# A change to a kernel

A Trainium2 kernel in Tile. Each change is traced through the code before it is run; then its result is given, and at the end why.

## The inputs

From the reference program:

~~~python
D_MODEL = 1024
BATCH = 1
SEQ = 1024
DEPTH = 1
DEC_BATCH = 8
DEC_SEQ = 4
PAST_LEN = 8192
PAGE_SIZE = 128
D_LRU = D_MODEL // 2
LRU_BLOCKS = 8
LRU_BW = D_LRU // LRU_BLOCKS
CONV_W = 4
LRU_C = 8.0
D_RWKV = D_MODEL - D_LRU
RWKV_HEAD = 64
RWKV_HEADS = D_RWKV // RWKV_HEAD
R_DECAY = 64
R_ICLR = 64
R_GATE = 128
D_MIX = D_LRU + D_RWKV
RWKV_PROJ_W = 3 * D_RWKV + R_DECAY + R_ICLR + R_GATE
IN_W = 2 * D_LRU + RWKV_PROJ_W
D_FF = 256 * ((8 * D_MODEL // 3 + 255) // 256)
N_MOD = 9
NORM_EPS = 1e-6
GN_EPS = 64e-5
L2_EPS = 1e-12
kernel_name = "hybrid_rglru_rwkv7_adaln_step"
~~~

The reference program's inputs, by name, type and shape:

~~~text
x_prompt: float32 [1, 1024, 1024]
x_sample: float32 [8, 4, 1024]
c_prompt: float32 [1, 1024]
c_sample: float32 [8, 1024]
state_lru_conv: float32 [1, 8, 3, 512]
state_lru_h: float32 [1, 8, 512]
state_rwkv_shift: float32 [1, 8, 1792]
state_rwkv_wkv: float32 [1, 8, 8, 64, 64]
w_ada: float32 [1, 1024, 9216]
b_ada: float32 [1, 9216]
ffn1_norm: float32 [1, 1024]
ffn1_w_gate: float32 [1, 1024, 2816]
ffn1_w_up: float32 [1, 1024, 2816]
ffn1_w_down: float32 [1, 2816, 1024]
mix_norm: float32 [1, 1024]
w_in: float32 [1, 1024, 2816]
w_out: float32 [1, 1024, 1024]
lru_conv_w: float32 [1, 4, 512]
lru_conv_b: float32 [1, 512]
lru_wx: float32 [1, 8, 64, 64]
lru_bx: float32 [1, 512]
lru_wa: float32 [1, 8, 64, 64]
lru_ba: float32 [1, 512]
lru_lambda: float32 [1, 512]
rwkv_mu: float32 [1, 1792]
rwkv_w0: float32 [1, 512]
rwkv_w2: float32 [1, 64, 512]
rwkv_a0: float32 [1, 512]
rwkv_a2: float32 [1, 64, 512]
rwkv_g2: float32 [1, 128, 512]
rwkv_k_k: float32 [1, 512]
rwkv_k_a: float32 [1, 512]
rwkv_r_k: float32 [1, 8, 64]
rwkv_ln_w: float32 [1, 512]
rwkv_ln_b: float32 [1, 512]
ffn2_norm: float32 [1, 1024]
ffn2_w_gate: float32 [1, 1024, 2816]
ffn2_w_up: float32 [1, 1024, 2816]
ffn2_w_down: float32 [1, 2816, 1024]
final_norm: float32 [1024]
~~~

## The kernel

This version passes the check below. Parts that the changes do not touch are left out, as marked.

~~~python
import numpy as np
from contextlib import ExitStack, contextmanager
import concourse.bass as bass
import concourse.tile as tile
from concourse import mybir
F32 = mybir.dt.float32
F32R = mybir.dt.float32r
AF = mybir.ActivationFunctionType
ALU = mybir.AluOpType
PSUM = bass.MemoryType.PSUM
D, NP, NB, TS = 1024, 1024, 8, 4
T = NP + NB * TS
KD = D // 128
DFF = 2816
NH = DFF // 128
CH = [(0, 384), (384, 384), (768, 288)]
PL = NP - 768
NORM_EPS = 1e-6
GROUPS = [(0, 3), (3, 4)] + [(g, g + 3) for g in range(4, 22, 3)]
DL = 0.6065306597126334
CL = 64
NC = NP // CL
GN_EPS = 64e-5
L2_EPS = 1e-12
V_N1, V_NM, V_N2, V_NF = 72, 80, 88, 96
V_CW, V_CB, V_BX, V_BA, V_LAM = 104, 120, 124, 128, 132
V_MU, V_W0, V_A0, V_KK, V_KA, V_RK, V_LNW, V_LNB = 136, 150, 154, 158, 162, 166, 170, 174
def trunk(tc, a):
    nc = tc.nc
    es = ExitStack()
    const = es.enter_context(tc.tile_pool(name="const", bufs=1, reuse_waits="tile"))
    PL_, m = {}, {}
    def split(raw, hi, lo):
        nc.scalar.activation(hi, raw, AF.Copy)
        nc.vector.tensor_tensor(lo, raw, hi.bitcast(F32), op=ALU.subtract)
    def weight(src):
        r = PL_["w"].tile([128, 1024], F32, "wr", "wr")
        nc.sync.dma_start(r if len(src.shape) == 2 else r.rearrange("p (k o) -> p k o", k=src.shape[1]), src)
        h = PL_["w"].tile([128, 1024], F32R, "wh", "wh")
        l = PL_["w"].tile([128, 1024], F32R, "wl", "wl")
        split(r, h, l)
        return h, l
    def mm3(ps, parts):
        n = len(parts)
        for i, (wh, wl, xh, xl) in enumerate(parts):
            nc.tensor.matmul(ps, wh, xl, start=(i == 0), stop=False)
            nc.tensor.matmul(ps, wl, xh, start=False, stop=False)
            nc.tensor.matmul(ps, wh, xh, start=False, stop=(i == n - 1))
    class Pool:
        def __init__(self, pool, bufs):
            self.pool, self.bufs = pool, bufs
        def tile(self, shape, dt, tag, name):
            return self.pool.tile(shape, dt, tag=tag, name=name, bufs=self.bufs[tag])
    def opened(ph, name, bufs, **kw):
        return Pool(ph.enter_context(tc.tile_pool(name=name, bufs=1, **kw, reuse_waits="tile")), bufs)
    P = opened(es, "ps", {"mm": 3, "q": 2, "wu": 2, "py": 1}, space=PSUM)
    fn = [0]
    def F(shape, name):
        fn[0] += 1
        return P.tile(shape, F32, tag=("mm", "q", "wu", "mm", "q", "wu", "mm")[fn[0] % 7], name=name)
    def MM(shape, name):
        return P.tile(shape, F32, tag="mm", name=name)
    def PY(shape, name):
        return P.tile(shape, F32, tag="py", name=name)
    vec = const.tile([128, 178], F32, name="vec")
    nc.sync.dma_start(vec, a["vec"])
    cT = const.tile([128, KD, 32], F32, name="cT")
    nc.vector.memset(cT, 0.0)
    ctr = const.tile([128, KD, 9], F32, name="ctr")
    nc.sync.dma_start(ctr, a["cT"])
    nc.scalar.activation(cT[:, :, 0:9], ctr, AF.Silu)
    ones = const.tile([128, 1], F32, name="ones")
    nc.vector.memset(ones, 1.0 / D)
    ident = const.tile([128, 128], F32, name="ident")
    from concourse.masks import make_identity
    make_identity(nc, ident)
    eps = const.tile([128, 1], F32, name="eps")
    nc.vector.memset(eps, NORM_EPS)
    hp = es.enter_context(tc.tile_pool(name="hp", bufs=1, reuse_waits="tile"))
    PL_["mc"] = es.enter_context(tc.tile_pool(name="mc", bufs=1, side="right", reuse_waits="tile"))
    mod = const.tile([128, 72, 9], F32, name="mod")
    E = const.tile([128, 9], F32, name="E")
    nc.vector.tensor_tensor(E, ident[:, 0:9], ident[:, 32:41], op=ALU.add)
    nc.vector.tensor_tensor(E, E, ident[:, 64:73], op=ALU.add)
    nc.vector.tensor_tensor(E, E, ident[:, 96:105], op=ALU.add)
    def ada(b, ps_, sp):
        t0, st = (b, KD) if b < KD else (2 * b, 1)
        ps = ps_([128, 256], "adaps")
        for hf in range(2):
            w = PL_["w"].tile([128, 1024], F32, "wr", "wa").rearrange("p (q o) -> p q o", q=4)
            nc.sync.dma_start(w, a["w_ada"][b, hf])
            for q in range(4):
                nc.tensor.matmul(ps[32 * q:32 * q + 32, :], cT[:, 4 * hf + q, :], w[:, q, :],
                                 start=(hf == 0), stop=(hf == 1), tile_position=(0, 32 * q))
            if hf == 0:
                yield
        r = sp.tile([128, 256], F32, tag="adar", name="adar")
        nc.scalar.activation(r, ps, AF.Copy)
        pt = ps_([128, 2, 9], "adat")
        for j in range(2):
            nc.tensor.matmul(pt[:, j, :], r[:, 128 * j:128 * j + 128], E, start=True, stop=True)
        e = t0 + st + 1
        nc.vector.tensor_tensor(mod[:, t0:e:st, :], pt, vec[:, t0:e:st].unsqueeze(2).to_broadcast([128, 2, 9]), op=ALU.add)
        yield
    def coeff(s, i, k, gcol):
        nc.vector.scalar_tensor_tensor(s[:, k, :], mod[:, 8 * i + k, :], 1.0,
                                       vec[:, gcol + k:gcol + k + 1].to_broadcast([128, 9]), op0=ALU.add, op1=ALU.mult)
    def rstd_of(ci, ps_, sp):
        c, n = CH[ci]
        b = n // 4
        acc = sp.tile([128, n], F32, tag="acc", name="nacc")
        for k in range(KD):
            if k == 0:
                nc.scalar.activation(acc, x[:, 0, c:c + n], AF.Square)
            else:
                sq = sp.tile([128, n], F32, tag="sq", name="nsq")
                nc.scalar.activation(sq, x[:, k, c:c + n], AF.Square)
                nc.vector.tensor_tensor(acc, acc, sq, op=ALU.add)
        ps = ps_([b, 4], "nps")
        for s in range(4):
            nc.tensor.matmul(ps[:, s:s + 1], acc[:, b * s:b * s + b], ones, start=(s == 0), stop=(s == 3))
        rn = sp.tile([128, 4], F32, tag="rn", name="rn")
        nc.scalar.activation(rn[0:b], ps, AF.Sqrt, bias=eps[0:b])
        nc.vector.reciprocal(rn[0:b], rn[0:b])
        pb = ps_([128, n], "npb")
        for s in range(4):
            nc.tensor.matmul(pb[:, b * s:b * s + b], rn[0:b, s:s + 1].to_broadcast([b, 128]), ident[0:b, 0:b], start=True, stop=True)
        rs = sp.tile([128, n], F32, tag="rs", name="nrs")
        nc.scalar.activation(rs, pb, AF.Copy)
        return rs
    def norm(k, ci, rs, sc, i_sh, h, sp):
        c, n = CH[ci]
        np_ = n if ci < 2 else PL
        t = sp.tile([128, n], F32, tag="t", name="nt")
        sh = mod[:, 8 * i_sh + k, :]
        nc.vector.scalar_tensor_tensor(t[:, 0:np_], x[:, k, c:c + np_], sc[:, k, 0:1], rs[:, 0:np_],
                                       op0=ALU.mult, op1=ALU.mult)
        hi, lo = h[ci][0][:, k, 0:np_], h[ci][1][:, k, 0:np_]
        nc.scalar.activation(hi, t[:, 0:np_], AF.Identity, bias=sh[:, 0:1])
        nc.vector.scalar_tensor_tensor(lo, t[:, 0:np_], sh[:, 0:1], hi.bitcast(F32), op0=ALU.add, op1=ALU.subtract)
    def norm_samples(rs, sc, i_sh, h, sp):
        t = sp.tile([128, KD, 32], F32, tag="t", name="nts")
        tk = t.rearrange("p k (b s) -> p k b s", b=NB)
        xs = x[:, :, NP:T]
        nc.vector.tensor_tensor(t, xs, rs[:, PL:PL + 32].unsqueeze(1).to_broadcast([128, KD, 32]), op=ALU.mult)
        nc.vector.tensor_tensor(tk, tk, sc[:, :, 1:9].unsqueeze(3).to_broadcast([128, KD, NB, TS]), op=ALU.mult)
        nc.vector.tensor_tensor(tk, tk, mod[:, 8 * i_sh:8 * i_sh + 8, 1:9].unsqueeze(3).to_broadcast([128, KD, NB, TS]), op=ALU.add)
        split(t, h[2][0][:, :, PL:PL + 32], h[2][1][:, :, PL:PL + 32])
    def acc_x(ps, ci, ob, g, gs):
        c, n = CH[ci]
        np_ = n if ci < 2 else PL
        nc.vector.scalar_tensor_tensor(x[:, ob, c:c + np_], ps[:, 0:np_], g[:, ob, 0:1], x[:, ob, c:c + np_],
                                       op0=ALU.mult, op1=ALU.add)
        if np_ < n:
            nc.vector.tensor_tensor(sacc[:, ob, :], ps[:, np_:n], sacc[:, ob, :], op=ALU.add)
    sacc = const.tile([128, KD, 32], F32, name="sacc")
    def add_samples(g):
        sv = sacc.rearrange("p k (b s) -> p k b s", b=NB)
        nc.vector.tensor_tensor(sv, sv, g[:, :, 1:9].unsqueeze(3).to_broadcast([128, KD, NB, TS]), op=ALU.mult)
        nc.vector.tensor_tensor(x[:, :, NP:T], x[:, :, NP:T], sacc, op=ALU.add)
    def ffn(pre, h, gc, sp, hid, done, bg=iter(())):
        nc.vector.memset(sacc, 0.0)
        for g0, g1 in GROUPS:
            ms = list(range(g0, g1))
            hid_t = []
            for m in ms:
                wg = weight(a[pre + "_w_gate"][m])
                next(bg, None)
                wu = weight(a[pre + "_w_up"][m])
                next(bg, None)
                fh = hid.tile([128, T], F32R, tag="fh", name="fh")
                fl = hid.tile([128, T], F32R, tag="fl", name="fl")
                hid_t.append((fh, fl))
                for ci, (c, n) in enumerate(CH):
                    pg = F([128, n], "pg")
                    pu = F([128, n], "pu")
                    for ps, w in ((pg, wg), (pu, wu)):
                        mm3(ps, [(w[0][:, 128 * k:128 * k + 128], w[1][:, 128 * k:128 * k + 128],
                                  h[ci][0][:, k], h[ci][1][:, k]) for k in range(KD)])
                    sg = sp.tile([128, n], F32, tag="t", name="sg")
                    nc.scalar.activation(sg, pg, AF.Silu)
                    hf = sp.tile([128, n], F32, tag="t", name="hf")
                    nc.vector.tensor_tensor(hf, pu, sg, op=ALU.mult)
                    split(hf, fh[:, c:c + n], fl[:, c:c + n])
            wd = []
            for m in ms:
                wd.append(weight(a[pre + "_w_down"][m]))
                next(bg, None)
            last = g1 == NH
            for ci, (c, n) in enumerate(CH):
                for ob in range(KD):
                    ps = F([128, n], "pd")
                    mm3(ps, [(wd[j][0][:, 128 * ob:128 * ob + 128], wd[j][1][:, 128 * ob:128 * ob + 128],
                              hid_t[j][0][:, c:c + n], hid_t[j][1][:, c:c + n]) for j in range(len(ms))])
                    acc_x(ps, ci, ob, gc, None)
                if last and ci == 2:
                    add_samples(gc)
                if last:
                    done(ci)
    dram = es.enter_context(tc.tile_pool(name="dram", bufs=1, space=bass.MemoryType.DRAM))
    RW = 2304
    dC = [dram.tile([NP, RW], F32, name=f"dc{h}") for h in range(2)]
    MN = (256, 0)
    OV = (0, 2048)
    O2, OT, OG = 1024, 1536, 1792
    dKs = dram.tile([2, 2, 32, 2, 192], F32, name="dks")
    dM = dram.tile([4, NC, 128, 64], F32, name="dm")
    dGs = dram.tile([2, 2, 32, 2, 128], F32, name="dgs")
    dAs = dram.tile([128, 4, 2, 32], F32, name="das")
    dBV = dram.tile([2, 64, 2, 2, T], F32, name="dbv")
    dY = dram.tile([4, 128, T], F32, name="dy")
    dT1 = dram.tile([4, NC, 2, 32, 32], F32, name="dt1")
    def rows(h, off, n):
        return dC[h][:, off:off + n].rearrange("(c s) f -> s c f", s=CL)
    def smp(ap, w=TS):
        return ap.rearrange("p (b s) -> p b s", s=w)
    def chk(ap, w=CL):
        return ap.rearrange("p (c s) -> p c s", s=w)
    def mixer_consts():
        m = {}
        g2 = PL_['mc'].tile([128, 512], F32, name="g2w")
        nc.sync.dma_start(g2, a["g2"])
        m["g2"] = g2
        for n, sh in (("cmask", [128, 128]), ("smask", [32, 64]), ("bmask", [128, NB]), ("shiftT", [128, 14, NB]),
                      ("convT", [128, 4, NB, 3]), ("h0T", [128, 4, NB])):
            m[n] = PL_['mc'].tile(sh, F32, name=n)
            nc.sync.dma_start(m[n], a[n])
        bo = PL_['mc'].tile([128, 128], F32, name="bo")
        nc.vector.memset(bo, 0.0)
        nc.vector.memset(bo[0:64, 0:64], 1.0)
        nc.vector.memset(bo[64:128, 64:128], 1.0)
        m["bo"] = bo
        hv = PL_['mc'].tile([128, 178], F32, name="hv")
        nc.vector.tensor_scalar(hv, vec, 0.5, None, op0=ALU.mult)
        m["hv"] = hv
        om = PL_['mc'].tile([128, 14], F32, name="om")
        nc.vector.tensor_scalar(om, vec[:, V_MU:V_MU + 14], -1.0, 1.0, op0=ALU.mult, op1=ALU.add)
        m["om"] = om
        oka = PL_['mc'].tile([128, 4], F32, name="oka")
        nc.vector.tensor_scalar(oka, hv[:, V_KA:V_KA + 4], -1.0, 1.0, op0=ALU.mult, op1=ALU.add)
        m["oka"] = oka
        m["shO"] = PL_['mc'].tile([128, 14, 9], F32, name="shO")
        m["cvO"] = PL_['mc'].tile([128, 4, 9, 3], F32, name="cvO")
        m["hO"] = PL_['mc'].tile([128, 4, 9], F32, name="hO")
        m["pc"] = PL_['mc'].tile([128, NC, 4], F32, name="pc")
        m["pcs"] = PL_['mc'].tile([128, 4, NB], F32, name="pcs")
        e2 = PL_['mc'].tile([128, 1], F32, name="gneps")
        nc.vector.memset(e2, GN_EPS)
        m["gneps"] = e2
        lam = vec[:, V_LAM:V_LAM + 4]
        t = [PL_['mc'].tile([128, 4], F32, name=f"spt{i}") for i in range(5)]
        nc.scalar.activation(t[0], lam, AF.Abs)
        nc.scalar.activation(t[0], t[0], AF.Exp, scale=-1.0)
        nc.vector.tensor_scalar(t[1], t[0], 2.0, None, op0=ALU.add)
        nc.vector.reciprocal(t[1], t[1])
        nc.vector.tensor_tensor(t[1], t[0], t[1], op=ALU.mult)
        nc.vector.tensor_tensor(t[2], t[1], t[1], op=ALU.mult)
        nc.vector.memset(t[3], 1.0 / 21)
        for d in range(19, 0, -2):
            nc.vector.tensor_tensor(t[3], t[3], t[2], op=ALU.mult)
            nc.vector.tensor_scalar(t[3], t[3], 1.0 / d, None, op0=ALU.add)
        nc.vector.tensor_tensor(t[3], t[3], t[1], op=ALU.mult)
        nc.vector.tensor_scalar(t[4], lam, -1.0, 0.0, op0=ALU.mult, op1=ALU.max)
        nc.vector.scalar_tensor_tensor(t[4], t[3], 2.0, t[4], op0=ALU.mult, op1=ALU.add)
        m["sp4"] = PL_['mc'].tile([128, 4], F32, name="sp4")
        m["nsp8"] = PL_['mc'].tile([128, 4], F32, name="nsp8")
        nc.vector.tensor_scalar(m["sp4"], t[4], 4.0, None, op0=ALU.mult)
        nc.vector.tensor_scalar(m["nsp8"], t[4], -8.0, None, op0=ALU.mult)
        m["wg"] = []
        for n in ("lru_wx", "lru_wa"):
            w = PL_['mc'].tile([128, 4, 128], F32, name=n)
            nc.vector.memset(w, 0.0)
            for p in range(2):
                nc.sync.dma_start(w[64 * p:64 * p + 64, :, 64 * p:64 * p + 64],
                                  a[n].rearrange("(f p) i j -> p i f j", p=2)[p])
            m["wg"].append(w)
        return m
    def proj(*tis):
        W = [weight(a["w_in"][ti]) for ti in tis]
        for ci, (c, n) in enumerate(CH):
            for j, w in enumerate(W):
                ps = MM([128, n], "pj") if len(W) == 1 else F([128, n], "pj")
                mm3(ps, [(w[0][:, 128 * k:128 * k + 128], w[1][:, 128 * k:128 * k + 128],
                          h2[ci][0][:, k], h2[ci][1][:, k]) for k in range(KD)])
                yield (ci, c, n, ps) if len(W) == 1 else (j, ci, c, n, ps)
    def evac_pad(R, pad, ps, ci, c, n):
        w = pad + TS
        o_ = pad + NP
        if ci < 2:
            nc.scalar.activation(R[:, pad + c:pad + c + n], ps, AF.Copy)
        else:
            nc.scalar.activation(R[:, pad + c:pad + NP], ps[:, 0:PL], AF.Copy)
            nc.scalar.activation(smp(R[:, o_:o_ + NB * w], w)[:, :, pad:w], smp(ps[:, PL:n]), AF.Copy)
    class Shifted:
        def __init__(self, mi):
            self.mi = mi
            self.xs = S("xs")
        def put(self, ci, c, n, ps):
            mi, xs = self.mi, self.xs
            mu = vec[:, V_MU + mi:V_MU + mi + 1]
            add = lambda o, p: nc.vector.scalar_tensor_tensor(o, p, mu, o, op0=ALU.mult, op1=ALU.add)
            np_ = n if ci < 2 else PL
            nc.scalar.activation(xs[:, c:c + n], ps, AF.Copy, scale=m["om"][:, mi:mi + 1])
            add(xs[:, c + 1:c + np_], ps[:, 0:np_ - 1])
            if ci > 0:
                add(xs[:, c:c + 1], self.edge)
            if ci < 2:
                self.edge = PL_["sm_"].tile([128, 1], F32, tag="edge", name="edge", bufs=4)
                nc.vector.tensor_copy(self.edge, ps[:, n - 1:n])
            else:
                sv, pv = smp(xs[:, NP:T]), smp(ps[:, PL:n])
                add(sv[:, :, 1:4], pv[:, :, 0:3])
# ... lines 313 to 315 left out
        def end(self):
            return self.xs
    def shifted(mi, wi):
        s = Shifted(mi)
        for p in proj(wi):
            s.put(*p)
        return s.end()
    qn = [0]
    def Q(shape, name):
        qn[0] += 1
        return P.tile(shape, F32, tag=("q", "wu")[qn[0] % 2], name=name)
    def gram(src, X, incl, swap):
        for c0 in range(0, NC, 8):
            pg = Q([128, 8, CL], "pgm")
            for c in range(8):
                t0 = CL * (c0 + c)
                for par in range(2):
                    v, o = slice(64 * par, 64 * par + 64), 64 * (par ^ swap)
                    nc.tensor.matmul(pg[o:o + 64, c], src[v, t0:t0 + CL], X[v, t0:t0 + CL], start=True, stop=True,
                                     tile_position=(64 * par, o))
            gm = PL_['sm_'].tile([128, 8, CL], F32, tag="gm", name="gm")
            nc.vector.tensor_tensor(gm, pg, m["cmask"][:, 64 * incl:64 * incl + 64].unsqueeze(1).to_broadcast([128, 8, CL]), op=ALU.mult)
            yield c0, gm
    def state_side(hp_, j, X):
        for h in range(2):
            nc.gpsimd.dma_start(rows(h, MN[h] + 128 * (4 * h + hp_) + 64 * j, CL), chk(X[64 * h:64 * h + 64, 0:NP]))
    def value_side(hp_, j, c0, gm):
        for h in range(2):
            nc.gpsimd.dma_start(rows(h, MN[h] + 128 * (4 * (1 - h) + hp_) + 64 * j, CL)[:, c0:c0 + 8], gm[64 * h:64 * h + 64])
    def prep_k(hp_, wa, k_=None):
        col = lambda t, i: t[:, i + hp_:i + hp_ + 1]
        k_ = shifted(4 + hp_, 12 + hp_) if k_ is None else k_
        th, ta = Lg("th"), S("ta")
        for ci, (c, n) in enumerate(CH):
# ... lines 350 to 367 left out
        rn = PL_['sm_'].tile([128, 9, 2], F32, tag="rn", name="rn")
        for s in range(9):
            n = 128 if s < 8 else 32
            nc.tensor.matmul(st[0:n, s, :], kk[:, 128 * s:128 * s + n], m["bo"][:, 0:128:64], start=True, stop=True)
        for ap in (lambda t: t[:, 0:8, :], lambda t: t[0:32, 8, :]):
            nc.scalar.activation(ap(rn), ap(st), AF.Sqrt)
            nc.vector.tensor_scalar(ap(rn), ap(rn), L2_EPS, None, op0=ALU.max)
            nc.vector.reciprocal(ap(rn), ap(rn))
        for s0 in (0, 4, 8):
            ns = 4 if s0 < 8 else 1
            w = 512 if s0 < 8 else 32
            pb = Q([128, w], "pb")
            for s in range(s0, s0 + ns):
                n = 128 if s < 8 else 32
                for j in range(2):
                    nc.tensor.matmul(pb[64 * j:64 * j + 64, 128 * (s - s0):128 * (s - s0) + n],
# ... lines 384 to 387 left out
        A = S("A")
# ... lines 389 to 396 left out
        D_ = nc.gpsimd.dma_start
# ... lines 398 to 405 left out
    def grams_s(hp_, j, kt, bt, X):
        pg = [Q([32, 2, 32], "pgs") for par in range(2)]
        for kb, src in ((0, kt), (1, bt)):
            for par in range(2):
                v = slice(64 * par, 64 * par + 64)
                nc.tensor.matmul(pg[par][:, kb], src[v, NP:T], X[v, NP:T], start=True, stop=True, tile_position=(64 * par, 0))
        for par in range(2):
            gm = PL_['sm_'].tile([32, 2, 32], F32, tag="gms", name="gms")
            nc.vector.tensor_tensor(gm, pg[par], m["smask"][:, 32 * j:32 * j + 32].unsqueeze(1).to_broadcast([32, 2, 32]), op=ALU.mult)
            nc.gpsimd.dma_start(dGs[par, hp_ % 2, :, hp_ // 2].rearrange("s (k j t) -> s k j t", k=2, j=2)[:, :, j], gm)
    def prep_rv(hp_, kt, bt, Pp, Ps):
        col = lambda t, i: t[:, i + hp_:i + hp_ + 1]
        D_ = nc.gpsimd.dma_start
# ... lines 419 to 425 left out
        rk = PL_['sm_'].tile([128, 128], F32, tag="rk", name="rk")
        nc.vector.tensor_scalar(rk, m["bo"], col(vec, V_RK), None, op0=ALU.mult)
        for c0, gm in gram(kt, r_, 1, 1):
            value_side(hp_, 1, c0, gm)
# ... lines 430 to 434 left out
        for ci, (c, n) in enumerate(CH):
# ... lines 436 to 440 left out
        for s in range(9):
            n = 128 if s < 8 else 32
            pt = Q([128, 3, 128], "ptr")
            for j, src in enumerate((kt, bt, v_)):
                nc.tensor.transpose(pt[0:n, j, :], src[:, 128 * s:128 * s + n], ident)
            if s % 4 == 0:
                kb = PL_['sm_'].tile([128, 4, 2, 3, 64], F32, tag="kbv", name="kbv")
# ... lines 448 to 451 left out
                for par in range(2):
                    o2 = O2 + 64 * (4 * par + hp_)
                    for j, h, off in ((0, 1 - par, MN[1 - par] + o2), (1, par, MN[par] + o2), (2, 1 - par, OV[1 - par] + 64 * hp_)):
                        nc.scalar.dma_start(dC[h][128 * (s - 3):128 * (s + 1), off:off + 64].rearrange("(b r) f -> r b f", r=128), kb[:, :, par, j])
    def trow(par, g, s0, t0):
        off = MN[par] + OT + 64 * g + t0
        return dC[par][:, off:off + 32].rearrange("(c s) t -> c s t", s=CL)[:, s0:s0 + 32]
    def inverse(b):
        D_ = nc.gpsimd.dma_start
        M = PL_["iv"].tile([128, 32, 32], F32, tag="iM", name="iM")
        Tt = PL_["iv"].tile([128, 1024], F32, tag="iT", name="iT")
        tmp = PL_["iv"].tile([128, 1024], F32, tag="iX", name="iX")
        T3 = Tt.rearrange("p (s t) -> p s t", t=32)
        parts = [(32 * (2 * par + h), par, h, 64 * par + 32 * h) for par in range(2) for h in range(2)]
        mb = dM[2 * b:2 * b + 2].rearrange("g c s t -> (g c) s t")
        for q, par, h, r0 in parts:
            nc.sync.dma_start(M[q:q + 32], mb[:, r0:r0 + 32, 32 * h:32 * h + 32])
        nc.vector.memset(Tt, 0.0)
        nc.vector.memset(Tt[:, 0:1024:33], 1.0)
        for t in range(1, 32):
            tv = tmp[:, 0:t * t].rearrange("p (i j) -> p i j", j=t)
            nc.vector.tensor_tensor(tv, T3[:, 0:t, 0:t], M[:, 0:t, t].unsqueeze(1).to_broadcast([128, t, t]), op=ALU.mult)
            nc.vector.tensor_reduce(T3[:, 0:t, t:t + 1], tv, axis=mybir.AxisListType.X, op=ALU.add)
        nc.vector.tensor_copy(tmp.rearrange("p (t s) -> p t s", s=32), T3.rearrange("p s t -> p t s"))
        gc = slice(2 * b, 2 * b + 2)
        for q, par, h, r0 in parts:
            for g in range(2):
                D_(trow(par, 2 * b + g, 32 * h, 32 * h), T3[q + 16 * g:q + 16 * g + 16])
            if h == 0:
                D_(dT1[gc, :, par].rearrange("g c t s -> (g c) t s"), tmp[q:q + 32].rearrange("p (t s) -> p t s", s=32))
        return M, tmp
    def last_on(*engines):
        tr = nc.cur_bb.bb.instructions
        return [next(i for i in reversed(tr) if i.engine == e.engine) for e in engines]
    def merge(b, M, tmp):
        D_ = nc.gpsimd.dma_start
        st = ExitStack()
        for i in last_on(nc.tensor, nc.scalar, nc.sync):
            st.enter_context(tc.issue_after(i))
        mb = dM[2 * b:2 * b + 2].rearrange("g c s t -> (g c) s t")
        gc = slice(2 * b, 2 * b + 2)
        MA = M
        TX = tmp.rearrange("p (n t) -> p n t", t=32)
        for par in range(2):
            r0 = 64 * par
            nc.sync.dma_start(MA[r0:r0 + 32], mb[:, r0:r0 + 32, 32:64].rearrange("n s t -> s n t"))
            nc.sync.dma_start(TX[r0:r0 + 32], dT1[gc, :, par].rearrange("g c s t -> s (g c) t"))
            for g in range(2):
                nc.sync.dma_start(TX[r0 + 32:r0 + 64, NC * g:NC * g + NC], trow(par, 2 * b + g, 32, 32).rearrange("c s t -> s c t"))
        for half in range(2):
            pa = P.tile([128, NC, 32], F32, tag="py", name="pa")
            for n in range(NC):
                for par in range(2):
                    r0 = 64 * par
                    nc.tensor.matmul(pa[r0 + 32:r0 + 64, n, :], MA[r0:r0 + 32, NC * half + n, :], TX[r0:r0 + 32, NC * half + n, :],
                                     start=True, stop=True, tile_position=(r0, r0 + 32))
            for par in range(2):
                r0 = 64 * par + 32
                nc.scalar.activation(MA[r0:r0 + 32, NC * half:NC * half + NC], pa[r0:r0 + 32], AF.Copy)
        for half in range(2):
            pa = P.tile([128, NC, 32], F32, tag="py", name="pa")
            for n in range(NC):
                for par in range(2):
                    r0 = 64 * par
                    nc.tensor.matmul(pa[r0:r0 + 32, n, :], MA[r0 + 32:r0 + 64, NC * half + n, :], TX[r0 + 32:r0 + 64, NC * half + n, :],
                                     start=True, stop=True, tile_position=(r0 + 32, r0))
            for par in range(2):
                r0 = 64 * par
                nc.scalar.activation(TX[r0:r0 + 32, NC * half:NC * half + NC], pa[r0:r0 + 32], AF.Copy)
                D_(trow(par, 2 * b + half, 0, 32).rearrange("c s t -> s c t"), TX[r0:r0 + 32, NC * half:NC * half + NC])
        st.close()
    QS = [(q, q // 2, q % 2, slice(32 * q, 32 * q + 32)) for q in range(4)]
    def vterm(ps, gm, kb, stop):
        for g2 in range(2):
            for q, par, g1, qs in QS:
                nc.tensor.matmul(ps[qs, g2, :], gm[qs, g2, 0:32], kb[qs, g2, 128:192], start=(g2 == 0), stop=stop and g2 == 1,
                                 tile_position=(32 * q, 32 * q))
    def mterm(ps, gm, U):
        for g2 in range(2):
            for q, par, g1, qs in QS:
                nc.tensor.matmul(ps[qs, g2, :], gm[qs, g2, 64:96], U[qs, g2, :], start=True, stop=True, tile_position=(32 * q, 32 * q))
    def yterm(ps, gm, kb, U, j, start, stop):
        for g2 in range(2):
            for q, par, g1, qs in QS:
                nc.tensor.matmul(ps[qs, g2, :], gm[qs, g2, 32 + 64 * j:64 + 64 * j], kb[qs, g2, 128:192] if j == 0 else U[qs, g2, :],
                                 start=start and g2 == 0, stop=stop and g2 == 1, tile_position=(32 * q, 32 * q))
    def pairs(f):
        for g in range(4):
            for par in range(2):
                f(g, par, slice(64 * par, 64 * par + 64), g == 0)
    def chain():
        mm = nc.tensor.matmul
        def load(c):
            ch = PL_['rg'].tile([128, 2560], F32, tag="ch", name="ch")
            X2 = PL_['rg'].tile([128, 8, 64], F32, tag="X2", name="X2")
            for h in range(2):
                r = slice(64 * h, 64 * h + 64)
                nc.scalar.dma_start(ch[r, 256 * h:256 * h + RW], dC[h][CL * c:CL * c + CL])
                nc.scalar.dma_start(X2[r, 4 - 4 * h:8 - 4 * h].rearrange("p g v -> p (g v)"), dC[h][CL * c:CL * c + CL, OV[h]:OV[h] + 256])
            x1 = lambda par: ch[:, 0:256].rearrange("p (g v) -> p g v", g=4) if par else ch[:, 2304:2560].rearrange("p (g v) -> p g v", g=4)
            v4 = lambda o, n: ch[:, 256 + o:256 + o + n].rearrange("p (g t) -> p g t", t=64)
            return x1, X2, ch[:, 256:1280].rearrange("p (h j t) -> p h j t", h=8, j=2), v4(O2, 512), v4(OT, 256), v4(OG, 256)
        fill = w_out()
        late, ready, wait, F0, FN = None, 0, 0, 5, 1
        def need(n):
            nonlocal wait
            for _ in range(n):
                if c >= F0 and ready >= wait:
                    wait = next(fill, 0) or 0
        hot = lambda: tc.high_priority(3000)
        with hot():
            nxt = load(0)
        for par in range(2):
            nc.vector.memset(nxt[0](par)[64 * par:64 * par + 64], 0.0)
        for c in range(NC):
            x1, X2, L1, L2, tt, g2_ = nxt
            with hot():
                nxt = load(c + 1) if c + 1 < NC else None
                pcb = m["pc"][:, c, :].unsqueeze(2).to_broadcast([128, 4, 64])
                Sd = PL_['stp'].tile([128, 4, 64], F32, tag="Sd", name="Sd")
# ... lines 572 to 574 left out
                pw = P.tile([128, 4, 64], F32, tag="wu", name="pw")
                pairs(lambda g, par, v, st: mm(pw[v, g], L1[:, 4 * par + g, 0], x1(par)[:, g], start=True, stop=True, tile_position=(0, 64 * par)))
                W = PL_['stp'].tile([128, 4, 64], F32, tag="W", name="W")
                nc.scalar.activation(W, pw, AF.Copy)
            need(FN)
            with hot():
                pu = P.tile([128, 4, 64], F32, tag="wu", name="pu")
# ... lines 582 to 585 left out
            if late:
                with hot():
                    post_b(*late)
                late = None
                ready += 2 * CL
            with hot():
                pd = P.tile([128, 4, 64], F32, tag="wu", name="pd")
                pairs(lambda g, par, v, st: mm(pd[v, g], L2[:, 4 * par + g], X2[:, 4 * par + g], start=True, stop=True, tile_position=(0, 64 * par)))
                t = PL_['stp'].tile([128, 4, 64], F32, tag="t", name="St")
                nc.vector.tensor_tensor(t, pd, pcb, op=ALU.mult)
                if nxt:
                    for par in range(2):
                        v = slice(64 * par, 64 * par + 64)
                        nc.vector.tensor_tensor(nxt[0](par)[v], t[v], Sd[v], op=ALU.add)
                else:
                    nc.vector.tensor_tensor(t, t, Sd, op=ALU.add)
                    nc.gpsimd.dma_start(a["p_wkv"], t)
                e = c % 2
                if e == 0:
                    py = P.tile([128, 2, 4, 64], F32, tag="py", name="py")
                pairs(lambda g, par, v, st: mm(py[v, e, g], L1[:, 4 * par + g, 1], x1(par)[:, g], start=st and e == 0, stop=False, tile_position=(0, 64 * par)))
                pairs(lambda g, par, v, st: mm(py[v, e, g], g2_[v, g], X2[v, 4 * par + g], start=False, stop=(g == 3 and e == 1),
                                               tile_position=(64 * par, 64 * par)))
                if e:
# ... lines 610 to 614 left out
    def group_norm(py, nh, o):
        tl = lambda n, sh: o(sh, F32, n)
        mu = tl("gmu", [128, nh])
        nc.vector.tensor_reduce(mu.unsqueeze(2), py, axis=mybir.AxisListType.X, op=ALU.add)
        nc.vector.tensor_scalar(mu, mu, 1.0 / 64, None, op0=ALU.mult)
        yc = tl("yc", [128, nh, 64])
        nc.vector.tensor_tensor(yc, py, mu.unsqueeze(2).to_broadcast([128, nh, 64]), op=ALU.subtract)
# ... lines 622 to 629 left out
    def gated(t0, w, src, o, tag):
# ... lines 631 to 638 left out
        pg = P.tile([128, 4, w], F32, tag=tag, name="pgt")
# ... lines 640 to 644 left out
    def gn_tile(sh, dt, n):
        return PL_["gn_"].tile(sh, dt, tag=n, name=n)
    def post_a(py):
        return group_norm(py, 8, gn_tile)
    def post_b(yc, t0):
        o = gn_tile
        pt = P.tile([128, 2, 2, 2, CL], F32, tag="q", name="ptY")
        for c in range(2):
            for p in range(2):
                nc.tensor.transpose(pt[:, c, p].rearrange("p a t -> p (a t)"), yc[:, 4 * c + 2 * p:4 * c + 2 * p + 2].rearrange("p a b -> p (a b)"), ident)
        o1 = gated(t0, 2 * CL, lambda j: pt[:, :, j // 2, j % 2, :], o, "q")
        ci = t0 // 384
        hi, lo = m["y"][ci]
        c = t0 - CH[ci][0]
        split(o1, hi[:, 4:8, c:c + 2 * CL], lo[:, 4:8, c:c + 2 * CL])
# ... lines 660 to 672 left out
    def sample_rwkv():
        late = PL_["mc"].tile([128, 4, 32], F32, name="late")
# ... lines 675 to 678 left out
        def o(sh, dt, n):
            if n == "o1":
                return late
            t, c0, w = lay[n]
            r = t[:, c0:c0 + w]
            if len(sh) == 3:
                r = r.rearrange("p (a b) -> p a b", a=sh[1])
            if len(sh) == 4:
                r = r.rearrange("p (a b c) -> p a b c", a=sh[1], b=sh[2])
            return r
        ar, kb, gm = o([128, 4, 2, 32], F32, "ar"), o([128, 2, 192], F32, "kb"), o([128, 2, 128], F32, "gm")
        S0 = [S("sS", 1024).rearrange("p (g b v) -> p g b v", g=2, b=NB) for _ in range(2)]
        for i in range(2):
            nc.sync.dma_start(S0[i], a["wkvT"][:, 2 * i:2 * i + 2])
        nc.gpsimd.dma_start(ar, dAs)
        nc.gpsimd.dma_start(kb, dKs.rearrange("a g t l f -> (a g t) l f"))
        nc.gpsimd.dma_start(gm, dGs.rearrange("a g t l f -> (a g t) l f"))
        bm = m["bmask"].unsqueeze(2).to_broadcast([128, NB, 64])
        def from_state(j, ps_small):
            out = o([128, 2, 64], F32, f"W{j}")
            nc.vector.tensor_copy(out, ps_small)
            for g2 in range(2):
# ... lines 701 to 706 left out
                t = PL_["iv"].tile([128, 1024], F32, tag="iT", name="sx")[:, 0:512].rearrange("p (b v) -> p b v", b=NB)
# ... lines 708 to 714 left out
        W = from_state(0, pw)
        U = W
        for i in range(TS - 1):
            pu = Q([128, 2, 64], "pus")
            mterm(pu, gm, U)
            U = o([128, 2, 64], F32, f"U{i % 2}")
            nc.vector.tensor_tensor(U, pu, W, op=ALU.add)
        py = Q([128, 2, 64], "pys")
# ... lines 723 to 725 left out
        for g2 in range(2):
            es_ = PL_["iv"].tile([128, 1024], F32, tag="iT", name="se").rearrange("p (j b v) -> p j b v", j=2, b=NB)
            for j in range(2):
                src = kb[:, g2, 128:192] if j == 0 else U[:, g2]
                nc.vector.tensor_tensor(es_[:, j], src.unsqueeze(1).to_broadcast([128, NB, 64]), bm, op=ALU.mult)
            for l in range(2):
# ... lines 732 to 740 left out
                nc.vector.tensor_tensor(S0[g2][:, l], S0[g2][:, l], m["pcs"][:, g, :].unsqueeze(2).to_broadcast([128, NB, 64]), op=ALU.mult)
            nc.sync.dma_start(a["s_wkv"][:, 2 * g2:2 * g2 + 2], S0[g2])
        return late
    def lru(f):
        col = lambda i: vec[:, i + f:i + f + 1]
        R = LR("R", 3 + NP + 56)
# ... lines 747 to 749 left out
        for ci, c, n, ps in proj(f):
# ... lines 751 to 754 left out
        for j in (3, 0, 1, 2):
            w = vec[:, V_CW + 4 * j + f:V_CW + 4 * j + f + 1]
            for out, src in ((xc[:, 0:NP], R[:, j:j + NP]), (smp(xc[:, NP:T]), Rs[:, :, j:j + 4])):
                if j == 3:
                    nc.scalar.activation(out, src, AF.Identity, scale=w, bias=col(V_CB))
                else:
                    nc.vector.scalar_tensor_tensor(out, src, w, out, op0=ALU.mult, op1=ALU.add)
        gx, ga = LR("gx"), LR("ga")
        for ci, (c, n) in enumerate(CH):
            for w, dst, vb in ((m["wg"][0], gx, V_BX), (m["wg"][1], ga, V_BA)):
                ps = P.tile([128, n], F32, tag="mm", name="pgl")
# ... lines 766 to 775 left out
        t = PL_['mc'].tile([128, NB, 1], F32, name=f"lt{f}")
# ... lines 777 to 784 left out
        for ci, c, n, ps in proj(4 + f):
# ... lines 786 to 788 left out
    def w_out():
        for half in range(2):
            W = []
            for og in range(2):
                W.append([weight(a["w_out"][4 * half + 2 * j:4 * half + 2 * j + 2, :, 512 * og:512 * og + 512].rearrange("k p o -> p k o")) for j in range(2)])
                for ci, og_ in [(ci, og) for ci in range(3)] if half == 0 else [] if og == 0 else [(ci, g) for ci in range(3) for g in range(2)]:
                    c, n = CH[ci]
                    if half and og_ == 0:
                        yield min(c + n, NP)
                    for o in range(4):
                        ps = MM([128, n], "po")
                        w = [(W[og_][k // 2], slice(512 * (k % 2) + 128 * o, 512 * (k % 2) + 128 * o + 128)) for k in range(4)]
                        mm3(ps, [(w[k][0][0][:, w[k][1]], w[k][0][1][:, w[k][1]],
                                  m["y"][ci][0][:, 4 * half + k], m["y"][ci][1][:, 4 * half + k]) for k in range(4)])
                        acc_x(ps, ci, 4 * og_ + o, g2c, None)
                        yield 0
                    if half == 1 and og_ == 1:
                        if ci == 2:
                            add_samples(g2c)
                        norm3(ci)
    @contextmanager
    def in_order(engine):
        traced = nc.cur_bb.bb.instructions
        n = len(traced)
        yield
        prev = None
        for i in traced[n:]:
            if i.engine == engine.engine:
                if prev is not None:
                    tc.add_manual_dep(i, prev.name, mybir.DependencyInfo(mybir.DependencyClass.NoSync, mybir.DependencyReason.DATA), reason="order")
                prev = i
    def h_tile(nm, ci):
        return tuple(hp.tile([128, KD, CH[ci][1]], F32R, tag=f"h{ci}{p}", name=f"h{ci}{p}{nm}") for p in "hl")
    def h_tiles(nm):
        return [h_tile(nm, ci) for ci in range(3)]
    def normed(nm, ps_, sp, sc, i_sh):
        h = []
        def done(ci):
            r = rstd_of(ci, ps_, sp)
            h.append(h_tile(nm, ci))
            for k in range(KD):
                norm(k, ci, r, sc, i_sh, h, sp)
            if ci == 2:
                norm_samples(r, sc, i_sh, h, sp)
        return h, done
    xT = a["xT"].rearrange("(k p) t -> p k t", p=128)
    sc1 = const.tile([128, KD, 9], F32, name="sc1")
    sc2 = const.tile([128, KD, 9], F32, name="sc2")
    sc3 = const.tile([128, KD, 9], F32, name="sc3")
    g1c = const.tile([128, KD, 9], F32, name="g1c")
    g3c = const.tile([128, KD, 9], F32, name="g3c")
    g2c = mod[:, 40:48, :]
    dX = dram.tile([128, KD, T], F32, name="dx")
    def ffn_pools(ph):
        hid = ph.enter_context(tc.tile_pool(name="hid", bufs=3, side="right", reuse_waits="tile"))
        sp = opened(ph, "sp", {"t": 3, "sq": 2, "acc": 1, "rs": 2, "adar": 1, "rn": 2}, side="right")
        return hid, sp
    with ExitStack() as ph:
        xp = ph.enter_context(tc.tile_pool(name="xp", bufs=1, reuse_waits="tile"))
        x = xp.tile([128, KD, T], F32, tag="x", name="x")
        PL_["w"] = opened(ph, "wp", {"wr": 3, "wh": 4, "wl": 4}, side="right")
        hid, sp = ffn_pools(ph)
        h1 = h_tiles("1")
        for ci, (c, n) in enumerate(CH):
            nc.sync.dma_start(x[:, :, c:c + n], xT[:, :, c:c + n])
            rs = rstd_of(ci, F, sp)
            for k in range(KD):
                if ci == 0:
                    for _ in ada(k, F, sp):
                        pass
                    coeff(sc1, 1, k, V_N1)
                norm(k, ci, rs, sc1, 0, h1, sp)
        norm_samples(rs, sc1, 0, h1, sp)
        def rest():
            for b in range(KD, 36):
                yield from ada(b, PY, sp)
                if b == 11:
                    nc.scalar.activation(g1c, mod[:, 16:24, :], AF.Copy, scale=0.5)
                if b == 23:
                    for k in range(KD):
                        coeff(sc2, 4, k, V_NM)
                if b == 35:
                    for k in range(KD):
                        coeff(sc3, 7, k, V_N2)
                    nc.scalar.activation(g3c, mod[:, 64:72, :], AF.Copy, scale=0.5)
            m.update(mixer_consts())
        bg = rest()
        h2, norm2 = normed("2", PY, sp, sc2, 3)
        def done(ci):
            norm2(ci)
            c, n = CH[ci]
            nc.sync.dma_start(dX[:, :, c:c + n], x[:, :, c:c + n])
        ffn("ffn1", h1, g1c, sp, hid, done, bg=bg)
        for _ in bg:
            pass
    with ExitStack() as ph:
        PL_["w"] = opened(ph, "w1", {"wr": 1, "wh": 2, "wl": 2}, side="right")
        ml = ph.enter_context(tc.tile_pool(name="ml", bufs=1, side="right", reuse_waits="tile"))
        wa = ph.enter_context(tc.tile_pool(name="wap", bufs=1, reuse_waits="tile")).tile([128, T], F32, name="wa")
        lr = opened(ph, "lr", {"r": 4})
        PL_["iv"] = ph.enter_context(tc.tile_pool(name="iv", bufs=1, reuse_waits="tile"))
        sl = opened(ph, "sl", {"s": 4})
        ll = opened(ph, "ll", {"l": 6})
        PL_["sm_"] = ph.enter_context(tc.tile_pool(name="sm", bufs=2, reuse_waits="tile"))
        def S(name, n=T):
            return sl.tile([128, n], F32, "s", name)
        def Lg(name, n=T):
            return ll.tile([128, n], F32, "l", name)
        def LR(name, n=T):
            return lr.tile([128, n], F32, "r", name)
        m["w2"] = ml.tile([128, 512], F32, name="w2a2")
        nc.sync.dma_start(m["w2"], a["w2a2"])
        first = [Shifted(12), Shifted(4)]
        for j, *p in proj(20, 12):
            first[j].put(*p)
        xw = first[0].end()
        nc.scalar.activation(wa[0:64], xw[0:64], AF.Tanh)
        nc.scalar.activation(wa[64:128], xw[64:128], AF.Copy)
        rst = m["rst"] = ml.tile([128, T], mybir.dt.bfloat16, name="rst")
        nc.vector.memset(rst, 1.0)
        nc.vector.memset(rst[:, 0:NP:CL], 0.0)
        nc.vector.memset(rst[:, NP:T:TS], 0.0)
        kp = {}
        k0 = first[1].end()
        z = PL_["sm_"].tile([128, 8, CL], F32, tag="gm", name="zt").rearrange("p a b -> p (a b)")[0:32].rearrange("p (c t) -> p c t", t=32)
# ... lines 914 to 917 left out
        def gate():
            xg = shifted(13, 21)
            sgd = PL_["mc"].tile([128, T], F32, tag="sgd", name="sgd")
            nc.scalar.activation(sgd, xg, AF.Tanh, scale=0.5)
            nc.vector.tensor_scalar(sgd, sgd, 0.5, 0.5, op0=ALU.mult, op1=ALU.add)
            m["sgd"] = sgd
        iv = {}
        for st in "K0 K1 I0 L0 R0 K2 M0 L1 R1 K3 I1 G0 R2 R3 M1 S0 L2 L3".split():
            n = int(st[1])
            if st[0] == "K":
                kp[n] = prep_k(n, wa, None if n else k0)
            elif st[0] == "R":
                prep_rv(n, *kp[n])
# ... lines 931 to 936 left out
            elif st[0] == "G":
                gate()
            else:
                late = sample_rwkv()
    PL_["w"] = opened(es, "w2", {"wr": 1, "wh": 4, "wl": 4}, side="right")
    x = es.enter_context(tc.tile_pool(name="xp2", bufs=1, reuse_waits="tile")).tile([128, KD, T], F32, tag="x", name="x2")
    with ExitStack() as ph:
        PL_["rg"] = ph.enter_context(tc.tile_pool(name="rg", bufs=2, side="right", reuse_waits="tile"))
# ... lines 945 to 948 left out
        for c, n in CH:
            nc.sync.dma_start(x[:, :, c:c + n], dX[:, :, c:c + n])
        with ExitStack() as yx:
            yp = yx.enter_context(tc.tile_pool(name="yp", bufs=2, side="right", reuse_waits="tile"))
            for f in range(4):
                yr = yp.tile([128, T], F32, tag="yr", name="yr")
                nc.sync.dma_start(yr, dY[f])
                for ci, (c, n) in enumerate(CH):
                    split(yr[:, c:c + n], m["y"][ci][0][:, f], m["y"][ci][1][:, f])
        split(late, m["y"][2][0][:, 4:8, PL:PL + 32], m["y"][2][1][:, 4:8, PL:PL + 32])
        sp = opened(ph, "sp2", {"t": 2, "sq": 2, "acc": 1, "rs": 1, "rn": 1}, side="right")
        h3, norm3 = normed("3", MM, sp, sc3, 6)
        with in_order(nc.tensor):
            chain()
        nc.sync.dma_start(a["shO"], m["shO"])
        nc.sync.dma_start(a["cvO"], m["cvO"])
        nc.sync.dma_start(a["hO"], m["hO"])
    with ExitStack() as ph:
        hid, sp = ffn_pools(ph)
        yT = a["yT"].rearrange("(k p) t -> p k t", p=128)
        def final(ci):
            c, n = CH[ci]
            r = rstd_of(ci, PY, sp)
            yo = hp.tile([128, KD, n], F32, tag=f"h{ci}h", name="yo")
            for k in range(KD):
                nc.vector.scalar_tensor_tensor(yo[:, k], x[:, k, c:c + n], vec[:, V_NF + k:V_NF + k + 1], r, op0=ALU.mult, op1=ALU.mult)
                if k % 4 == 3:
                    nc.sync.dma_start(yT[:, k - 3:k + 1, c:c + n], yo[:, k - 3:k + 1])
        ffn("ffn2", h3, g3c, sp, hid, final)
    es.close()
def layout(i):
    f = lambda n: np.asarray(i[n])
    L = {}
    xt = np.concatenate([f("x_prompt").reshape(NP, D), f("x_sample").reshape(NB * TS, D)], 0)
    L["xT"] = xt.T
    c = np.concatenate([f("c_prompt"), f("c_sample")], 0)
    L["cT"] = c.T.reshape(KD, 128, 9).transpose(1, 0, 2)
    w = f("w_ada")[0].reshape(2, 4, 128, 72, 128)
    order = [t for j in range(KD) for t in (j, KD + j)] + list(range(2 * KD, 72))
    L["w_ada"] = w[:, :, :, order].reshape(2, 4, 128, 36, 256).transpose(3, 0, 2, 1, 4)
    for p in ("ffn1", "ffn2"):
        for n in ("gate", "up"):
            L[f"{p}_w_{n}"] = f(f"{p}_w_{n}")[0].reshape(KD, 128, NH, 128).transpose(2, 1, 0, 3).reshape(NH, 128, 1024)
# ... lines 992 to 994 left out
    L["w_out"] = f("w_out")[0][np.concatenate([np.arange(512), 512 + perm])].reshape(KD, 128, D)
    pm = lambda n, v: v[..., perm] if n in ("rwkv_ln_w", "rwkv_ln_b") else v
    vs = [pm(n, f(n)).reshape(-1, 128) for n in ("b_ada", "ffn1_norm", "mix_norm", "ffn2_norm", "final_norm", "lru_conv_w", "lru_conv_b",
          "lru_bx", "lru_ba", "lru_lambda", "rwkv_mu", "rwkv_w0", "rwkv_a0", "rwkv_k_k", "rwkv_k_a", "rwkv_r_k", "rwkv_ln_w", "rwkv_ln_b")]
# ... lines 999 to 1005 left out
    L["wkvT"] = f("state_rwkv_wkv")[0].reshape(NB, 4, 2, 64, 64).transpose(2, 4, 1, 0, 3).reshape(128, 4, NB, 64)
    p, t = np.arange(128)[:, None] % CL, np.arange(CL)[None, :]
    L["cmask"] = np.concatenate([t > p, t >= p], 1).astype(np.float32)
    p, t = np.arange(128)[:, None] % 32, np.arange(32)[None, :]
    L["smask"] = (np.concatenate([t > p, t >= p], 1) & np.tile(p // TS == t // TS, (1, 2)))[0:32].astype(np.float32)
    L["bmask"] = (p // TS == np.arange(NB)[None, :]).astype(np.float32)
    return {k: np.ascontiguousarray(v) for k, v in L.items()}
_OUTS = {"yT": (D, T), "p_wkv": (128, 4, 64), "s_wkv": (128, 4, NB, 64), "shO": (128, 14, 9), "cvO": (128, 4, 9, 3), "hO": (128, 4, 9)}
def kernel(**inputs):
    import concourse.bacc as bacc
    from concourse.bass_utils import run_bass_kernel_spmd
    arrays = layout(inputs)
    nc = bacc.Bacc("TRN2", target_bir_lowering=False, num_devices=1)
    a = {}
    for n, v in arrays.items():
        a[n] = nc.dram_tensor(f"in_{n}", v.shape, mybir.dt.from_np(v.dtype), kind="ExternalInput").ap()
    for n, shape in _OUTS.items():
        a[n] = nc.dram_tensor(f"out_{n}", shape, F32, kind="ExternalOutput").ap()
    with tile.TileContext(nc, schedule_with_timeline_sim=True) as tc:
        trunk(tc, a)
    r = run_bass_kernel_spmd(nc, [{f"in_{n}": v for n, v in arrays.items()}], core_ids=[0]).results[0]
# ... lines 1027 to 1038 left out
~~~

## The check

Each version is built for the chip and then run in the instruction-level simulator with its race detector on. The run must end, and the outputs must be finite and agree with the reference within bounds. A version can fail by a data race, a semaphore race, a deadlock, NaN or inf, wrong values, a read of memory that it has not written, or a refusal by the build. The simulator fills memory that was never written with NaN and refuses most reads of bytes that still belong to an earlier tile. Tile gives a tile its slot at its first write; tiles of one tag take their slots in the order in which the code first writes them, while other ready work may be reordered; a deadlock over slots is found when the kernel is built.

## Change 1, to the kernel above

~~~diff
--- before.py
+++ after.py
@@ -62,6 +62,9 @@
         return P.tile(shape, F32, tag="mm", name=name)
     def PY(shape, name):
         return P.tile(shape, F32, tag="py", name=name)
+    def last_on(*engines):
+        tr = nc.cur_bb.bb.instructions
+        return [next(i for i in reversed(tr) if i.engine == e.engine) for e in engines]
     vec = const.tile([128, 178], F32, name="vec")
     nc.sync.dma_start(vec, a["vec"])
     cT = const.tile([128, KD, 32], F32, name="cT")
@@ -158,16 +161,19 @@
         sv = sacc.rearrange("p k (b s) -> p k b s", b=NB)
         nc.vector.tensor_tensor(sv, sv, g[:, :, 1:9].unsqueeze(3).to_broadcast([128, KD, NB, TS]), op=ALU.mult)
         nc.vector.tensor_tensor(x[:, :, NP:T], x[:, :, NP:T], sacc, op=ALU.add)
-    def ffn(pre, h, gc, sp, hid, done, bg=iter(())):
+    def ffn(pre, h, gc, sp, hid, done, bg=iter(()), w0=None):
         nc.vector.memset(sacc, 0.0)
         for g0, g1 in GROUPS:
             ms = list(range(g0, g1))
             hid_t = []
             for m in ms:
-                wg = weight(a[pre + "_w_gate"][m])
-                next(bg, None)
-                wu = weight(a[pre + "_w_up"][m])
-                next(bg, None)
+                if w0 and m == 0:
+                    wg, wu = w0
+                else:
+                    wg = weight(a[pre + "_w_gate"][m])
+                    next(bg, None)
+                    wu = weight(a[pre + "_w_up"][m])
+                    next(bg, None)
                 fh = hid.tile([128, T], F32R, tag="fh", name="fh")
                 fl = hid.tile([128, T], F32R, tag="fl", name="fl")
                 hid_t.append((fh, fl))
@@ -480,9 +486,6 @@
             if h == 0:
                 D_(dT1[gc, :, par].rearrange("g c t s -> (g c) t s"), tmp[q:q + 32].rearrange("p (t s) -> p t s", s=32))
         return M, tmp
-    def last_on(*engines):
-        tr = nc.cur_bb.bb.instructions
-        return [next(i for i in reversed(tr) if i.engine == e.engine) for e in engines]
     def merge(b, M, tmp):
         D_ = nc.gpsimd.dma_start
         st = ExitStack()
@@ -849,14 +852,20 @@
         PL_["w"] = opened(ph, "wp", {"wr": 3, "wh": 4, "wl": 4}, side="right")
         hid, sp = ffn_pools(ph)
         h1 = h_tiles("1")
+        w0 = []
         for ci, (c, n) in enumerate(CH):
-            nc.sync.dma_start(x[:, :, c:c + n], xT[:, :, c:c + n])
+            with ExitStack() as late_:
+                if ci:
+                    late_.enter_context(tc.issue_after(last_on(nc.sync)[0]))
+                nc.sync.dma_start(x[:, :, c:c + n], xT[:, :, c:c + n])
             rs = rstd_of(ci, F, sp)
             for k in range(KD):
                 if ci == 0:
                     for _ in ada(k, F, sp):
                         pass
                     coeff(sc1, 1, k, V_N1)
+                    if k in (3, 5):
+                        w0.append(weight(a["ffn1_w_gate" if k == 3 else "ffn1_w_up"][0]))
                 norm(k, ci, rs, sc1, 0, h1, sp)
         norm_samples(rs, sc1, 0, h1, sp)
         def rest():
@@ -871,14 +880,15 @@
                     for k in range(KD):
                         coeff(sc3, 7, k, V_N2)
                     nc.scalar.activation(g3c, mod[:, 64:72, :], AF.Copy, scale=0.5)
-            m.update(mixer_consts())
+            with tc.issue_after(last_on(nc.sync)[0]):
+                m.update(mixer_consts())
         bg = rest()
         h2, norm2 = normed("2", PY, sp, sc2, 3)
         def done(ci):
             norm2(ci)
             c, n = CH[ci]
             nc.sync.dma_start(dX[:, :, c:c + n], x[:, :, c:c + n])
-        ffn("ffn1", h1, g1c, sp, hid, done, bg=bg)
+        ffn("ffn1", h1, g1c, sp, hid, done, bg=bg, w0=w0)
         for _ in bg:
             pass
     with ExitStack() as ph:
~~~

### Trace

1. The hunks, in order.
 - `last_on` moves up to just after `PY`. It is a Python helper and touches no buffer.
 - `ffn` gains `w0=None`. For `m == 0` with a non-empty `w0`, both `weight` calls and both `next(bg, None)` calls are skipped. This touches tags `wr`, `wh`, `wl` and the progress of the generator `bg`.
 - The old `last_on` is removed.
 - The prologue gets `w0 = []`. The loads of `x` for ci = 1, 2 go under `tc.issue_after(last_on(nc.sync)[0])`. At ci = 0, k = 3 and 5, `weight` is called for the gate and up blocks of m = 0.
 - `mixer_consts()` at the end of `rest` goes under `issue_after` of the last sync instruction.
 - The call of `ffn("ffn1", ...)` passes `w0=w0`.

2. The move of `last_on`. Its body reads only `nc`, bound at the top of `trunk`. `merge` still finds the name in the enclosing scope. At ci = 1 many sync instructions exist, for example `nc.sync.dma_start(vec, a["vec"])`, so `next(...)` finds one. Closed.

3. `issue_after` on the x loads. At ci = 1 the last traced sync instruction is the second `w_ada` load of `ada(7, ...)`, which follows the k = 5 weight load. The edge points from a later-traced DMA to an earlier one on the same engine. Could it close a cycle over slots? The earlier load waits for a `wr` slot, whose readers are matmuls with `cT` and splits. None of these reads `x[:, :, 384:768]`. At ci = 2 the target is the ci = 1 load of x, since `rstd_of` and `norm` issue no sync DMA. No cycle follows.

4. Slots for the early weights. The `wr` sequence of first writes is two tiles each for ada 0 to 3, then the gate weight, ada 4 and 5 (four tiles), the up weight, then ada 6 and 7 (four tiles). With 3 slots, each `wr` tile is released by its matmuls or by the two instructions of `split`, all of which can run at once. `wh` and `wl` have 4 slots and two of each are held until m = 0 ends. For m = 1 two more are taken, which makes 4. For m = 2 the gate weight needs the slot of gate 0, whose readers are the m = 0 matmuls. These need `h1` and the PSUM tiles from `F`, all traced earlier. No slot cycle is seen.

5. The tuple unpacking. `w0` receives the k = 3 gate and then the k = 5 up, and only inside `if ci == 0`. So the list has two entries, each `(h, l)`, and `wg, wu = w0` gives gate then up. The loop `for ps, w in ((pg, wg), (pu, wu))` therefore reads the right operands. Closed.

6. The lost `next(bg, None)` calls. Does any later read depend on how far `bg` has advanced? The generator runs `for b in range(KD, 36)`: `yield from ada(b, PY, sp)`, then the `if b == 11:` branch. `ada` yields once after `hf == 0` and once at its end, so two yields per b.
 - Next 1 and 2: b = 8.
 - Next 3 and 4: b = 9.
 - Next 5 and 6: b = 10.
 - Next 7: b = 11, first yield, after the first half's matmuls.
 - Next 8: b = 11, second yield, after the `mod` write.
 - Next 9: resumes after `yield from`, meets `b == 11`, traces `nc.scalar.activation(g1c, mod[:, 16:24, :], AF.Copy, scale=0.5)`, then goes on into b = 12.
 So `g1c` is written by the ninth `next`, and by nothing else.

7. The count before the first read of `g1c`. `GROUPS` begins with `(0, 3)`, so ms = 0, 1, 2.
 - Before the change: 2 × 3 calls in the gate/up loop and 3 in the `wd` loop, which is 9. The ninth call comes with m = 2 of `wd`, directly before the `for ci, (c, n) in enumerate(CH)` loop of `acc_x`. The passing code met the need with no call to spare.
 - After the change: m = 0 makes none, m = 1 and 2 make 4, `wd` makes 3, which is 7.
 The generator is then suspended at the first yield of b = 11. The write of `mod` columns 22 and 23 is not traced, nor is the copy into `g1c`.

8. The first read. The down loop of group (0, 3) calls `acc_x(ps, ci, ob, gc, None)` with gc = `g1c`. It executes `scalar_tensor_tensor(x[:, ob, c:c + np_], ps[:, 0:np_], g[:, ob, 0:1], x[...], op0=ALU.mult, op1=ALU.add)`. At ci = 0, ob = 0 it reads `g1c[:, 0, 0:1]`. Is there any earlier write? `g1c = const.tile([128, KD, 9], F32, name="g1c")` is not a write, and no memset of `g1c` is printed. The prologue's `ada` for k = 0..7 writes only `mod` columns 0 to 15 and `coeff` writes `sc1`.
 All 24 `acc_x` calls of the first group read it unwritten. The write comes with the second `next` of m = 3 in group (3, 4), the ninth call. Since it is traced after those reads, dependency tracking makes the write wait for the reads rather than the reverse. No schedule repairs this. The scalar operand is the never-written fill, and every prompt column of x would become NaN if execution went on.

9. The remaining counts, briefly. `rest` has 28 × 2 = 56 yields, so `mixer_consts` is traced by call 57. Calls total 66 − 2 = 64, so it still falls inside `ffn`. The `sc2` coefficients at b = 23 come with call 33, ahead of `done(0)` in the last group. Only the `g1c` deadline is missed.

10. `issue_after` around `mixer_consts`. The target is an earlier sync instruction, and the sync DMAs inside it queue behind that. The block holds no instruction that the earlier one waits for, so no fault is found there.

11. Weighing. One fault is certain on every schedule: `g1c` is read by the first group's `acc_x` two `next` calls before its only write is traced. NaN in x would follow, but the unwritten read is met first. The forecast is a failure by a read of memory that was never written.

Verdict before the run: it reads memory that it has not written, or goes out of bounds (chance of passing: 2 in 100).

### Result

The version read memory that it had not written, or went out of bounds.

~~~text
RuntimeError: Attempt to read data for sbuf tensor g1c_103 (id: 18) accessed memory that's uninitialized
~~~

## Trying a fix

Steps 6 to 8 already found this fault: the uninitialized `g1c_103` is the tile `g1c`, read after seven `next(bg, None)` calls when its only write needs nine. The repair must supply the two calls that the `w0` branch drops, at the place where they were dropped.

~~~diff
--- before.py
+++ after.py
@@ -170,4 +170,6 @@
                 if w0 and m == 0:
                     wg, wu = w0
+                    next(bg, None)
+                    next(bg, None)
                 else:
                     wg = weight(a[pre + "_w_gate"][m])
~~~

The first group again makes 6 + 3 = 9 calls, so the copy into `g1c` is traced before its first `acc_x`. The total returns to 66, and `mixer_consts` comes at call 57 as in the passing kernel. The two calls load `w_ada` for b = 8 through `wr`, whose earlier tiles can all be released, and use `py` alone. What remains is the risk of a slot deadlock or space fault from the early weights or the `issue_after` edges, which the first fault may have hidden. Chance of passing: 90 in 100.

The patched version passed the check.

The run confirms that nine calls before the first `acc_x` close the fault; the patched version was not run on a chip. The patch cures it and takes back only the skipping of the two `next` calls; the early weights and the `issue_after` edges stay. The calls need not stand at the place where they were dropped: by the count, two `next(bg, None)` calls just before `ffn("ffn1", ...)` would also do (not run). The first fault could not have hidden a slot deadlock of the failing version, since such a deadlock is found when the kernel is built and that fault was met in the simulator. "use `py` alone" holds only for PSUM: `r = sp.tile([128, 256], F32, tag="adar", name="adar")` takes SBUF too. No run tested the `issue_after` hunks alone.

## Why change 1 failed

Tile orders conflicting accesses to a tile in the order in which they are traced, so a write traced after a read of the same bytes waits for that read and cannot supply its data. The rule applies here because a generator traces the write, and only the `next` calls decide where it falls. Before the change, the gate/up loop and the `wd` loop of the first group together made just enough of those calls.

A chip would be harmed too (not run): the `acc_x` calls of the first group would scale by whatever bytes SBUF held, and `x` would be wrong.

The trace in hindsight. Steps 6 to 8 decided it and hold. The questions of steps 3, 4 and 10 about slot cycles and the added `issue_after` edges are settled for this check: the failing version was built and reached the simulator, and the patched version keeps those lines and passed.

To carry over. When a change skips a block that also advances a background generator, recount the `next` calls before the first read of everything the generator writes, since the passing code may have had none to spare.
